# A change to a kernel

A Trainium2 kernel in raw Bass. Each change is traced through the code before it is run; then its result is given, and at the end why.

## The inputs

From the reference program:

~~~python
D_MODEL = 1024
BATCH = 1
SEQ = 1024
DEPTH = 1
DEC_BATCH = 1
DEC_SEQ = 256
PAST_LEN = 128
F32 = jnp.float32
HEAD_DIM = 64
MIX_WIDTH = D_MODEL
N_HEADS_A = MIX_WIDTH // (2 * HEAD_DIM)
WIDTH_A = N_HEADS_A * HEAD_DIM
N_HEADS_B = MIX_WIDTH // (2 * HEAD_DIM)
N_KV_B = N_HEADS_B // 4
WIDTH_B = N_HEADS_B * HEAD_DIM
KV_WIDTH_B = N_KV_B * HEAD_DIM
IN_COLS = 3 * WIDTH_A + WIDTH_B + 2 * KV_WIDTH_B
SPLITS = (WIDTH_A, 2 * WIDTH_A, 3 * WIDTH_A, 3 * WIDTH_A + WIDTH_B, 3 * WIDTH_A + WIDTH_B + KV_WIDTH_B)
DILATED_PATTERNS = ((128, 1), (512, 4), (2048, 16))
ROPE_THETA = 500000.0
ROPE_DIMS_A = HEAD_DIM // 4
AXIAL_THETA = 10000.0
GRID_W = 64
Q_BLOCK = 128
N_GROUPS = 4
EXPERTS_PER_GROUP = 8
N_EXPERTS = N_GROUPS * EXPERTS_PER_GROUP
TOP_K_IN_GROUP = 2
D_EXPERT = D_MODEL // 2
MOE_BLOCK = 128
EPS = 1e-6
NEG = -1e30
kernel_name = 'hybrid_dilated_axial_hmoe_encoder'
_drawn_inputs = setup_inputs
def setup_inputs(seed: int = 0) -> dict:
    key = jax.random.key(seed)
    ks = jax.random.split(key, 26)
    D = D_MODEL
    nrm = jax.random.normal
    return {
        'x_prompt': nrm(ks[0], (BATCH, SEQ, D), F32),
        'x_sample': nrm(ks[1], (DEC_BATCH, DEC_SEQ, D), F32),
        'c_prompt': nrm(ks[2], (BATCH, D), F32),
        'c_sample': nrm(ks[3], (DEC_BATCH, D), F32),
        'ln1_g': 1.0 + 0.05 * nrm(ks[4], (DEPTH, D), F32),
        'ln2_g': 1.0 + 0.05 * nrm(ks[5], (DEPTH, D), F32),
        'w_ada': 0.5 * D ** -0.5 * nrm(ks[6], (DEPTH, D, 6 * D), F32),
        'b_ada': 0.02 * nrm(ks[7], (DEPTH, 6 * D), F32),
        'w_in': D ** -0.5 * nrm(ks[8], (DEPTH, D, IN_COLS), F32),
        'w_out': MIX_WIDTH ** -0.5 * nrm(ks[9], (DEPTH, MIX_WIDTH, D), F32),
        'qn_g': 1.0 + 0.05 * nrm(ks[10], (DEPTH, HEAD_DIM), F32),
        'kn_g': 1.0 + 0.05 * nrm(ks[11], (DEPTH, HEAD_DIM), F32),
        'on_a_g': 1.0 + 0.05 * nrm(ks[12], (DEPTH, WIDTH_A), F32),
        'on_b_g': 1.0 + 0.05 * nrm(ks[13], (DEPTH, WIDTH_B), F32),
        'w_rg': D ** -0.5 * nrm(ks[14], (DEPTH, D, N_GROUPS), F32),
        'b_rg': 0.01 * nrm(ks[15], (DEPTH, N_GROUPS), F32),
        'w_re': D ** -0.5 * nrm(ks[16], (DEPTH, D, N_EXPERTS), F32),
        'b_re': 0.01 * nrm(ks[17], (DEPTH, N_EXPERTS), F32),
        'w1': D ** -0.5 * nrm(ks[18], (DEPTH, N_EXPERTS, D, D_EXPERT), F32),
        'w3': D ** -0.5 * nrm(ks[19], (DEPTH, N_EXPERTS, D, D_EXPERT), F32),
        'w2': D_EXPERT ** -0.5 * nrm(ks[20], (DEPTH, N_EXPERTS, D_EXPERT, D), F32),
        'lnf_g': 1.0 + 0.05 * nrm(ks[21], (D,), F32),
        'w_adaf': 0.5 * D ** -0.5 * nrm(ks[22], (D, 2 * D), F32),
        'b_adaf': 0.02 * nrm(ks[23], (2 * D,), F32),
    }
def setup_inputs(seed=0):
    import zlib
    import numpy as np
    out = dict(_drawn_inputs(seed))
    spreads = {}
    factors = {'ln1_g': 4.974,
     'ln2_g': 3.299,
     'qn_g': 8.0,
     'kn_g': 8.0,
     'on_a_g': 4.43,
     'on_b_g': 4.625,
     'b_rg': 37.895,
     'b_re': 8.0}
    for name, (base, spread) in spreads.items():
        noise = np.random.default_rng([zlib.crc32(name.encode()), seed]).standard_normal(out[name].shape)
        drawn = base * np.exp(spread * noise) if base else spread * noise
        out[name] = jnp.asarray(drawn.astype(out[name].dtype))
    for name, factor in factors.items():
        out[name] = (out[name] * factor).astype(out[name].dtype)
    return out
~~~

## The kernel

This version passes the check below. Parts that the changes do not touch are left out, as marked.

~~~python
from contextlib import ExitStack
import numpy as np
import concourse.bass as bass
from concourse import mybir
F32 = mybir.dt.float32
F32R = mybir.dt.float32r
BF16 = mybir.dt.bfloat16
I32 = mybir.dt.int32
ALU = mybir.AluOpType
ACT = mybir.ActivationFunctionType
AX = mybir.AxisListType
P = 128
D = 1024
KC = D // P
# ... lines 15 to 18 left out
HD = 64
NHA = NHB = 8
NKVB = 2
NKH = NHA + NKVB
WA = NHA * HD
IN_COLS = 3 * WA + WA + 2 * NKVB * HD
EPS = 1e-6
NG, EPG, NE, FE = 4, 8, 32, 512
HALF = 512
SCALE = HD ** -0.5
VW = HD + 1
BW = HD + 2
VA = NHA * VW
WIN = 256
NOV = (2 * T) // P - 1
NBLK = NE + NOV
NRAW, NEXTRA = 12, 8
BLOCKS = [(0, 512), (512, 1024), (1024, 1536), (1536, 2048), (2048, 2304)]
class Steps:
    def __init__(self, eng, sem):
        self.eng, self.sem, self.base, self.n = eng, sem, 0, 0
# ... lines 40 to 46 left out
        self.base, self.n = i * per + self.kept, 0
    def leave(self, times):
        assert self.n == self.per, (self.n, self.per)
        self.base, self.n = self.kept + times * self.per, 0
class Memory:
    def __init__(self, nc, ctx, prefix, retired):
        self.nc, self.ctx, self.prefix, self.owned, self.retired = nc, ctx, prefix, [], retired
        ctx.callback(self.release)
    def release(self):
        self.retired.extend(self.owned)
    def block(self):
        self.clear_retired()
        return self.ctx.enter_context(self.nc.Block())
    def clear_retired(self):
        if self.retired:
            self.nc.clear_and_free_semaphores(self.retired)
            self.retired.clear()
    def sb(self, name, shape, dt=F32):
        return self.ctx.enter_context(self.nc.sbuf_tensor(f"{self.prefix}_{name}", shape, dt))
    def ps(self, name, shape=(P, 512), dt=F32):
        return self.ctx.enter_context(self.nc.psum_tensor(f"{self.prefix}_{name}", list(shape), dt))
    def sem(self, name):
        self.owned.append(self.nc.alloc_semaphore(f"{self.prefix}_{name}"))
        return self.owned[-1]
    def sems(self, name, n):
        return [self.sem(f"{name}{i}") for i in range(n)]
def make_identity(nc, eng, ident, sem):
    eng.memset(ident[:], 0.0).then_inc(sem, 1)
# ... lines 75 to 204 stand in the diff
        ident = m.sb("ident", [P, P])
        ss, ms, rstd = m.sb("ss", [P, 2]), m.sb("ms", [P, 2]), m.sb("rstd", [P, 2])
        ss8, ms8, rs8 = m.sb("ss8", [P, 8]), m.sb("ms8", [P, 8]), m.sb("rs8", [P, 8])
        neghalf, eps = m.sb("neghalf", [P, 8]), m.sb("eps", [P, 8])
        tp = m.ps("tp", (P, D))
        pp = [m.ps(f"pp{n}") for n in range(4)]
        names = ("const_made", "ss_ready", "ms_ready", "rstd_ready", "h_mul", "h_ready", "tp_ready",
                 "hi_ready", "hT_ready", "reduced", "ms8_ready", "rs8_ready", "dve_own")
        (const_made, ss_ready, ms_ready, rstd_ready, h_mul, h_ready, tp_ready, hi_ready, hT_ready, reduced,
         ms8_ready, rs8_ready, dve_own) = (m.sem(n) for n in names)
        proj_ready, copied, squared = m.sems("proj_ready", 5), m.sems("copied", 5), m.sems("squared", 5)
# ... lines 216 to 221 left out
        SCALED = [i for i, (v, _) in enumerate(PARTS) if vectors[v][3] is not None]
        NSLOT = len(PARTS) * KC // KS
        ring = m.sb("ring", [P, NR, KS, CW])
        row, norm_w = m.sb("row", [2, 2, CW]), m.sb("norm_w", [2, CW])
        pm = [m.ps(f"pm{i}", (P, HALF)) for i in range(2)]
        PLACES = [(t, n) for t in range(NT) for n in ((3, 4, 0, 1, 2) if t == LAST else (0, 1, 2, 3, 4))]
        PLACE_OF = {place: g for g, place in enumerate(PLACES)}
        ring_loaded, bias_loaded = m.sems("ring_loaded", NR), m.sems("bias_loaded", 2)
        ring_used, scaled, norm_w_loaded, row_stored = (
# ... lines 231 to 237 stand in the diff
        def order(last):
            return (3, 4, 0, 1, 2) if last else (0, 1, 2, 3, 4)
        stores = [(q_dram, 0, WA), (k_dram, 0, WA), (v_dram, 0, VA), (q_dram, WA, WA)]
        @block.sync
        def _(sp):
            def load_x(t, b):
                sp.dma_start(x[:, b, :], x_all[bass.ts(t, P), :]).then_inc(x_loaded[b], 16)
            def load_rope(t, b):
                sp.dma_start(rope[:, b, :], rope_tab[bass.ts(t, P), :]).then_inc(rope_loaded[b], 16)
# ... lines 247 to 254 left out
            def load_bias(i):
                v, part = PARTS[i]
                _, b, c0, norm = vectors[v]
                cols = slice(c0 + part * CW, c0 + (part + 1) * CW)
                if i >= 2:
                    sp.wait_ge(row_stored, 16 * (i - 1))
                sp.dma_start(row[:, i % 2, :], b[cols].unsqueeze(0).to_broadcast([2, CW])).then_inc(bias_loaded[i % 2], 16)
                if i in SCALED:
                    if SCALED.index(i):
                        sp.wait_ge(scaled, SCALED.index(i))
                    sp.dma_start(norm_w[:], norm[part * CW:(part + 1) * CW].unsqueeze(0).to_broadcast([2, CW])).then_inc(norm_w_loaded, 16)
            def store_row(i):
                v, part = PARTS[i]
                if i in SCALED:
                    sp.wait_ge(scaled, SCALED.index(i) + 1)
# ... lines 270 to 275 stand in the diff
            load_bias(1)
            def body(t, b, u, s_next, last):
                peeled = isinstance(t, int)
                if not peeled or t + 2 < NT:
                    sp.wait_ge(h_ready, t + 1)
# ... lines 281 to 287 stand in the diff
                        load_ring(slot + 1)
                        load_ring(slot + 2)
                    if slot >= 2 and slot % 2 == 0 and slot <= NSLOT:
# ... lines 291 to 293 left out
                    if n == 4:
                        sp.wait_ge(staged[4], t + 2)
                        sp.dma_start(k_dram[bass.ts(t, P), WA:WA + 128], stage[:, 1536:1664]).then_inc(stored[4], 16)
                        sp.dma_start(v_dram[bass.ts(t, P), VA:VA + 128], stage[:, 1664:1792]).then_inc(stored[4], 16)
# ... lines 298 to 303 left out
                    rows = values[:].rearrange("p h d -> p (h d)") if n == 2 else stage[:, PLACE[n]]
                    sp.dma_start(dst[bass.ts(t, P), c:c + w], rows).then_inc(stored[n], 16)
                if not peeled or t + 2 < NT:
                    load_rope(t + 2, b)
            tiles(sp, body)
            for n in range(4):
                sp.wait_ge(stored[n], 16 * (NT + 1))
            sp.wait_ge(stored[4], 32 * (NT + 1))
# ... lines 312 to 330 stand in the diff
                    pool.tensor_tensor(ms8[:, 0:w], ss8[:, 0:w], eps[:, 0:w], ALU.add).then_inc(ms8_ready, 1)
                    pool.wait_ge(ms8_ready, 2 * t + j + 1)
                    pool.tensor_tensor(rs8[:, 0:w], ms8[:, 0:w], neghalf[:, 0:w], ALU.pow).then_inc(rs8_ready, 1)
            tiles(pool, body)
        @block.scalar
# ... lines 336 to 355 stand in the diff
                        act.copy(values[:, :, 0:HD], pp[PLACE_OF[t, n] % 4][:].rearrange("p (h d) -> p h d", d=HD)).then_inc(copied[n], 1)
                    else:
                        act.copy(stage[:, PLACE[n]], pp[PLACE_OF[t, n] % 4][:, 0:hi - lo]).then_inc(copied[n], 1)
                    if n >= 3:
                        w = (512, 128)[n - 3]
                        act.wait_ge(staged[7 - n], t + 1)
                        act.activation(sq[:, 0:w], pp[PLACE_OF[t, n] % 4][:, 0:w], ACT.Square, scale=HD ** -0.5).then_inc(squared[n], 1)
# ... lines 363 to 367 left out
            tiles(act, body)
        @block.vector
        def _(dve):
# ... lines 371 to 380 stand in the diff
                dve.tensor_tensor(hT_lo[:, b].rearrange("p k t -> p (k t)"), tp[:],
                                  hT_hi[:, b].rearrange("p k t -> p (k t)").bitcast(F32), ALU.subtract).then_inc(hT_ready, 1)
            def rope_a(t, b, u, n, last):
                v = stage[:, PLACE[n]].rearrange("p (h d) -> p h d", d=HD)
                a, c = (z[:, 0:128].rearrange("p (h d) -> p h d", d=16) for z in (t1, t1[:, 128:256]))
                cos = rope[:, b, 0:16].unsqueeze(1).to_broadcast([P, 8, 16])
                sin = rope[:, b, 16:32].unsqueeze(1).to_broadcast([P, 8, 16])
                dve.wait_ge(copied[n], t + 2)
                dve.wait_ge(staged[(4, 0)[n]], t + 1 + int(last and n == 0))
                dve.wait_ge(rope_loaded[b], (u + 1) * 16)
# ... lines 391 to 395 left out
            def norm_b(t, b, u, n, last):
# ... lines 397 to 414 left out
                for c in range(2):
                    step = dve.tensor_tensor(s5[:, :, :, c, :], v5[:, :, :, 1 - c, :],
# ... lines 417 to 420 left out
            def take_row(i):
                dve.wait_ge(ring_used, (i + 1) * KC // KS)
                dve.wait_ge(bias_loaded[i % 2], 16 * (i // 2 + 1))
                r = row[:, i % 2, :]
                dve.tensor_tensor(r, r, pm[i % 2][0:2, 0:CW], ALU.add).then_inc(group_added, 1)
                for j in range(1, KS):
                    dve.wait_ge(group_added, KS * i + j)
                    dve.tensor_copy(moved[:], pm[i % 2][32 * j:32 * j + 2, 0:CW]).then_inc(group_moved, 1)
                    dve.wait_ge(group_moved, (KS - 1) * i + j)
                    dve.tensor_tensor(r, r, moved[:], ALU.add).then_inc(group_added, 1)
                if i in SCALED:
# ... lines 432 to 443 stand in the diff
                    if n != 2:
                        (norm_b if n >= 3 else rope_a)(t, b, u, n, last)
                    elif not last:
# ... lines 447 to 449 left out
        def _(pe):
            def transposes(t):
                pe.wait_ge(h_ready, t + 1)
# ... lines 453 to 457 left out
            def modulate(i):
                if i >= NSLOT:
                    return
                part, c = divmod(i, KC // KS)
                pe.wait_ge(ring_loaded[i % NR], 16 * (i // NR + 1))
                if part >= 2 and c == 0:
                    pe.wait_ge(group_added, KS * (part - 1))
                for k in range(KS):
# ... lines 466 to 483 stand in the diff
                                           stop=(k == KC - 1 and a is hT_lo))
# ... lines 485 to 490 stand in the diff
            tiles(pe, body)
class Ahead:
    def __init__(self, m):
        self.raw, self.ident = m.sb("raw", [P, NRAW, D]), m.sb("ident", [P, P])
        self.gain = m.sb("gain", [P, KC])
        self.raw_loaded, self.w_loaded = m.sems("raw_loaded", NRAW), m.sems("w_loaded", KC)
        self.o_loaded, self.x_loaded, self.gain_loaded = m.sems("o_loaded", 2), m.sems("x_loaded", 2), m.sem("gain_loaded")
    def load_weights(self, sp, w_out, on_a_g, on_b_g, x_all):
        half = P // 2
        sp.dma_start(self.gain[0:half, :], on_a_g.rearrange("(p k) -> p k", k=KC)).then_inc(self.gain_loaded, 16)
        sp.dma_start(self.gain[half:P, :], on_b_g.rearrange("(p k) -> p k", k=KC)).then_inc(self.gain_loaded, 16)
# ... lines 502 to 508 left out
def stage_dilated(nc, retired, ahead, kT_b, kL_b, v2_b, parts_b, qT_b, ident_f, ident, fold, q_dram, k_dram, v_dram, count_tab, branches, y_dram):
# ... lines 510 to 516 left out
    with ExitStack() as ctx:
# ... lines 518 to 543 left out
        block = m.block()
# ... lines 545 to 557 left out
        def _(sp):
            def load_heads(hp):
                cols, at = slice(hp * P, (hp + 1) * P), slice(hp % 2 * P, (hp % 2 + 1) * P)
# ... lines 561 to 579 left out
            for h in range(NHA):
# ... lines 581 to 597 left out
                if 1 <= h < NHA - 1:
                    if h == 1:
                        sp.wait_ge(zeros_made, 1)
                    first, end = NE + (h - 1) * NOV // (NHA - 2), NE + h * NOV // (NHA - 2)
# ... lines 602 to 607 left out
        def _(pool):
# ... lines 609 to 612 left out
            for h in range(NHA):
                cols = slice(h % 4 * HD, (h % 4 + 1) * HD)
# ... lines 615 to 629 left out
            for kv in range(NKVB):
                step = pool.tensor_tensor(v2_b[:, :, kv, 1, :], q[:, :, kv * HD:(kv + 1) * HD], v2_b[:, :, kv, 0, :].bitcast(F32),
# ... lines 632 to 634 left out
        def _(act):
            def split_hi(h):
                cols = slice(h % 4 * HD, (h % 4 + 1) * HD)
# ... lines 638 to 640 left out
                for c in range(2):
                    step = act.copy(parts_k[:, h % 2, :, c, :], k[:, :, cols])
# ... lines 643 to 908 left out
        block = m.block()
# ... lines 910 to 918 left out
        def halves(dst, u, hh, half):
            c = NT0 // 2
            if hh is not None:
                return dst[:, u % 2, half * c:(half + 1) * c, hh, :], tp[half][:].rearrange("p (c t) -> p c t", t=P)
            return (dst[:, u % 2, 0:2, 2 * half:2 * half + 2, :], tp[half][:].rearrange("p (h c t) -> p c h t", h=2, t=P))
# ... lines 924 to 1232 left out
        w_hi, w_lo = m.sb("w_hi", [P, KC, D], F32R), m.sb("w_lo", [P, KC, D], F32R)
        ring, ring_loaded, gain, ident = ahead.raw, ahead.raw_loaded, ahead.gain, ahead.ident
        raw_loaded, o_loaded, x_loaded, gain_loaded = ahead.w_loaded, ahead.o_loaded, ahead.x_loaded, ahead.gain_loaded
# ... lines 1236 to 1240 left out
        sq, h2T = m.sb("sq", [P, D]), m.sb("h2T", [P, KC, P])
        ss, ms, rstd = m.sb("ss", [P, 1]), m.sb("ms", [P, 1]), m.sb("rstd", [P, 1])
# ... lines 1243 to 1254 left out
        block = m.block()
# ... lines 1256 to 1270 left out
            def load_mods(s):
                for dst, v in ((g1, 2), (sh2, 3), (a2, 4)):
                    sp.dma_start(dst[:], mods[s, v, :].unsqueeze(0).to_broadcast([P, D])).then_inc(mods_loaded, 16)
# ... lines 1274 to 1297 left out
        def _(pool):
            pool.memset(neghalf[:], -0.5).then_inc(consts, 1)
            pool.memset(eps[:], EPS).then_inc(consts, 1)
            pool.wait_ge(consts, 2)
            def body(t, b, u, s):
                pool.wait_ge(ss_ready, t + 1)
                pool.tensor_tensor(ms[:], ss[:], eps[:], ALU.add).then_inc(ms_ready, 1)
                pool.wait_ge(ms_ready, t + 1)
                pool.tensor_tensor(rstd[:], ms[:], neghalf[:], ALU.pow).then_inc(rstd_ready, 1)
            tiles(pool, body)
# ... lines 1308 to 1458 left out
        before = m.sb("before", [P, NT + 1, NE], BF16)
# ... lines 1460 to 1465 left out
        pp = m.ps("pp", (P, (NT + 1) * NE))
# ... lines 1467 to 1470 left out
        block = m.block()
# ... lines 1472 to 1495 left out
        def _(sp):
            for n in range(NEXTRA):
                w, k = (w2[0], FE // P) if n < NEXTRA // 2 else (w3[1], KC)
                rows = slice(n, n + 1) if n < NEXTRA // 2 else slice(2 * n - NEXTRA, 2 * n - NEXTRA + 2)
                sp.dma_start(extra[:, n, :], w.rearrange("(p k) n -> p k n", k=k)[:, rows, :].rearrange("p k n -> p (k n)")
                             ).then_inc(extra_loaded[n], 16)
        @block.scalar
        def _(act):
            act.wait_ge(subbed, 1)
            act.activation(t4[:], t4[:], ACT.Exp).then_inc(exped, 1)
            act.wait_ge(d_ready, 1)
            act.activation(v2[:], v2[:], ACT.Exp).then_inc(e_ready, 1)
# ... lines 1508 to 1595 left out
        def _(pe):
            pe.wait_ge(consts, CONSTS)
            pe.wait_ge(sel_ready, 1)
            pe.matmul(pp[:], ones[:], before[:].rearrange("p t e -> p (t e)"), start=True, stop=False, skip_group_check=True)
            pe.matmul(pp[:, 0:NT * NE], upper[:], sel[:].rearrange("p t e -> p (t e)"), start=False, stop=True,
                      skip_group_check=True).then_inc(pos_ready, 1)
            for n in range(NCH * NT):
                if n % NT == 0:
                    pe.wait_ge(places_ready, n // NT + 1)
                mm = pe.matmul(tp[:, 0:NB2], at_place[:, n, :], in_blk[:, n, :], start=(n == 0), stop=(n == NCH * NT - 1))
            mm.then_inc(tokens_ready, 1)
def stage_experts(nc, retired, xg, x_loaded, ident, raw, raw_loaded, extra, extra_loaded, tokens, overflow, h2_dram, w1, w3, w2, y_dram):
    FC = FE // P
    CH, NSPL = D, 6
    with ExitStack() as ctx:
        m = Memory(nc, ctx, "exp", retired)
        w_hi, w_lo = m.sb("w_hi", [P, NSPL, CH], F32R), m.sb("w_lo", [P, NSPL, CH], F32R)
# ... lines 1613 to 1615 left out
        hT_hi, hT_lo = m.sb("hT_hi", [P, FC, P], F32R), m.sb("hT_lo", [P, FC, P], F32R)
        y = m.sb("y", [P, D])
        pa, pb, thp = m.ps("pa"), m.ps("pb"), m.ps("thp")
        py, txp = m.ps("py", (P, D)), m.ps("txp", (P, D))
# ... lines 1620 to 1627 left out
        block = m.block()
# ... lines 1629 to 1640 left out
        def experts(eng, body, tail=None):
# ... lines 1642 to 1920 left out
def stage_combine(nc, retired, raw, ident, gates, slots, x1, y_dram, mods, out):
    NY, NM, AHEAD = 3, 3, 4
    with ExitStack() as ctx:
# ... lines 1924 to 1926 left out
        ys, sq, res = m.sb("ys", [P, NY, D + 1]), m.sb("sq", [P, D + 1]), m.sb("res", [P, 2, D])
        ms, rstd, neghalf = m.sb("ms", [P, 2]), m.sb("rstd", [P, 2]), m.sb("neghalf", [P, 1])
# ... lines 1929 to 1931 left out
        (eps_made, half_made, gate_ready, mixed, gated, x2_ready, ms_ready, rstd_ready, scaled, res_ready) = (m.sem(n) for n in names)
        y_loaded = m.sems("y_loaded", NT)
        stored, g2_loaded, last_loaded = m.sems("stored", 2), m.sems("g2_loaded", 2), m.sems("last_loaded", 2)
        block = m.block()
        def seq(t):
            return int(t >= NT0)
        def load_mods(eng, s, which):
            for dst, v in which:
                eng.dma_start(dst[:, s, :], mods[s, v, :].unsqueeze(0).to_broadcast([P, D])).then_inc(
                    (g2_loaded if dst is g2 else last_loaded)[s], 16)
        @block.sync
        def _(sp):
            def store(t):
                sp.wait_ge(res_ready, t + 1)
                sp.dma_start(out[t * P:(t + 1) * P, :], res[:, t % 2, :]).then_inc(stored[t % 2], 16)
            load_mods(sp, 0, [(g2, 5)])
            sp.wait_ge(y_loaded[0], 32)
            load_mods(sp, 0, [(af, 7), (shf, 6)])
            for t in range(NT):
                store(t)
            for b in range(2):
                sp.wait_ge(stored[b], 16 * (NT // 2))
# ... lines 1954 to 1974 left out
        def _(act):
            for t in range(NT):
                for i in range(2):
                    step = act.activation(gate[:, t, i, :], ident[:], ACT.Copy, scale=gates[:, i, t:t + 1])
                step.then_inc(gate_ready, 1)
            act.wait_ge(eps_made, 1)
            for t in range(NT):
                if t == 2:
                    load_mods(act, 1, [(g2, 5), (af, 7), (shf, 6)])
                act.wait_ge(x2_ready, t + 1)
                if t:
                    act.wait_ge(ms_ready, t)
                if t >= 2:
                    act.wait_ge(rstd_ready, t - 1)
                act.activation(sq[:], ys[:, t % NY, :], ACT.Square, scale=D ** -0.5, accum_out=ms[:, t % 2:t % 2 + 1]
                               ).then_inc(ms_ready, 1)
# ... lines 1991 to 2018 left out
        def _(pe):
            for t in range(NT):
                pe.wait_ge(gate_ready, t + 1)
                pe.wait_ge(y_loaded[t], 32)
                if t >= NM:
                    pe.wait_ge(gated, t - NM + 1)
                for c in (0, HALF):
                    for i, y in enumerate((ya, yb)):
                        mm = pe.matmul(mix[t % NM][:, c:c + HALF], gate[:, t, i, :], y[:, t, c:c + HALF], start=(i == 0), stop=(i == 1))
                mm.then_inc(mixed, 1)
def hybrid_encoder_kernel(nc, x_all, c_all, ln1_g, ln2_g, w_ada, b_ada, w_in, w_out, qn_g, kn_g, on_a_g, on_b_g,
                          w_rg, b_rg, w_re, b_re, w1, w3, w2, lnf_g, w_adaf, b_adaf, rope_tab, count_tab, out):
    def scratch(name, shape):
        return nc.dram_tensor(name, shape, F32, kind="Internal").ap()
    mods = scratch("mods", (2, 8, D))
    q, k, v = scratch("q", (T, WA + NHB * HD)), scratch("k", (T, NKH * HD)), scratch("v", (T, VA + NKVB * HD))
    branches = scratch("near", (T, NHA, BW)), scratch("far", (S0, NHA, BW))
# ... lines 2036 to 2047 stand in the diff
    with ExitStack() as ctx:
        m = Memory(nc, ctx, "kv", retired)
        kT, kL, v2 = m.sb("kT", [P, NKVB, T], F32R), m.sb("kL", [P, NKVB, T], F32R), m.sb("v2", [P, NT, NKVB, 2, HD], F32R)
        partsB, qTB = m.sb("parts", [P, NHB, 2, HD], F32R), m.sb("qT", [P, NHB // NKVB, P], F32R)
        ident_f, ident, fold = ahead.ident, m.sb("ident", [P, P], F32R), m.sb("fold", [P, HD])
        stage_dilated(nc, retired, ahead, kT, kL, v2, partsB, qTB, ident_f, ident, fold, q, k, v, count_tab, branches, y)
        stage_grouped(nc, retired, ahead, w_out, on_a_g, on_b_g, x_all, kT, kL, v2, partsB, qTB, ident_f, ident, fold, q, branches, o)
    with ExitStack() as ctx:
        m = Memory(nc, ctx, "route", retired)
# ... lines 2057 to 2060 left out
        with ExitStack() as ring_ctx:
            raw, raw_loaded = ahead.raw, ahead.raw_loaded
# ... lines 2063 to 2066 left out
            xg, x_loaded = beside.sb("xg", [P, 2, D]), beside.sems("x_loaded", 2)
# ... lines 2068 to 2086 left out
def count_table():
# ... lines 2088 to 2090 left out
    key, row = np.arange(WIN)[None, :], np.arange(P)[:, None]
# ... lines 2092 to 2119 left out
~~~

## The check

Each version is built for the chip and then run in the instruction-level simulator with its race detector on. The run must end, and the outputs must be finite and agree with the reference within bounds. A version can fail by a data race, a semaphore race, a deadlock, NaN or inf, wrong values, a read of memory that it has not written, or a refusal by the build. The simulator fills memory that was never written with NaN and refuses most reads of bytes that still belong to an earlier tile.

## Change 1, to the kernel above

~~~diff
--- before.py
+++ after.py
@@ -75,130 +75,28 @@
     eng.wait_ge(sem, 1)
     eng.affine_select(out=ident[:], in_=ident[:], compare_op=ALU.not_equal, fill=1.0, base=0,
                       pattern=[[-1, P]], channel_multiplier=1).then_inc(sem, 1)
-def stage_modulation(nc, retired, w_hi, w_lo, cT, first, x_all, c_all, w_ada, b_ada, ln1_g, w_in, rope_tab, qn_g, kn_g, mods):
-    NR = 10
-    WHALF = IN_COLS // 2
-    NV, NC, NWC = 2, 2 * KC, 2 * KC
-    ON_POOL, ROW_AT = (1, 4, 7, 10), 6
-    ON_DVE = [n for n in range(NWC) if n not in ON_POOL]
-    with ExitStack() as ctx:
-        m = Memory(nc, ctx, "mod", retired)
-        ring = m.sb("ring", [P, NR, WHALF])
-        c_sb, norm_w, row = first.sh1[0:2, :], first.a1[0:2, :], first.x[0:2]
-        ident = m.sb("ident", [2, 2])
-        pc = m.ps("pc")
-        pm = [m.ps(f"pm{i}", [2, D]) for i in range(2)]
-        names = ("c_loaded", "silued", "id_made", "cT_ready", "cT_copied", "ring_used", "hi_ready", "lo_ready", "row_ready",
-                 "scaled", "norm_w_loaded", "row_stored", "pad_made", "pool_lo")
-        (c_loaded, silued, id_made, cT_ready, cT_copied, ring_used, hi_ready, lo_ready, row_ready,
-         scaled, norm_w_loaded, row_stored, pad_made, pool_lo) = (m.sem(n) for n in names)
-        ring_loaded = m.sems("ring_loaded", NR)
-        bias_loaded = m.sems("bias_loaded", 2)
-        def split_low(eng, n, made):
-            k, half = divmod(n, 2)
-            cols = slice(half * WHALF, (half + 1) * WHALF)
-            eng.wait_ge(hi_ready, n + 1)
-            eng.tensor_tensor(w_lo[:, k, cols], ring[:, (NC + n) % NR, :], w_hi[:, k, cols].bitcast(F32), ALU.subtract).then_inc(made, 1)
-        block = m.block()
-        @block.sync
-        def _(sp):
-            sp.dma_start(c_sb[:], c_all).then_inc(c_loaded, 16)
-            for n in range(NC + NWC):
-                if n >= NR:
-                    if n - NR < NC:
-                        sp.wait_ge(ring_used, n - NR + 1)
-                    elif n - NR - NC in ON_POOL:
-                        sp.wait_ge(pool_lo, ON_POOL.index(n - NR - NC) + 1)
-                    else:
-                        sp.wait_ge(lo_ready, ON_DVE.index(n - NR - NC) + 1)
-                k, v = (n % KC, n // KC) if n < NC else divmod(n - NC, 2)
-                w, width = (w_ada, D) if n < NC else (w_in, WHALF)
-                sp.dma_start(ring[:, n % NR, 0:width], w.rearrange("(p k) n -> p k n", k=KC)[:, k, v * width:(v + 1) * width]
-                             ).then_inc(ring_loaded[n % NR], 16)
-            sp.wait_ge(row_stored, 32)
-            first.load_tiles(sp, x_all, rope_tab, qn_g, kn_g)
-            first.load_mods(sp, mods, 0)
-        @block.gpsimd
-        def _(pool):
-            for v in range(NV):
-                pool.dma_start(row[:, v, :], b_ada[v * D:(v + 1) * D].unsqueeze(0).to_broadcast([2, D])).then_inc(bias_loaded[v], 16)
-            pool.dma_start(norm_w[:], ln1_g[:].unsqueeze(0).to_broadcast([2, D])).then_inc(norm_w_loaded, 16)
-            pool.memset(ident[:], 0.0).then_inc(id_made, 1)
-            pool.wait_ge(id_made, 1)
-            pool.affine_select(out=ident[:], in_=ident[:], compare_op=ALU.not_equal, fill=1.0, base=0,
-                               pattern=[[-1, 2]], channel_multiplier=1).then_inc(id_made, 1)
-            pool.wait_ge(row_ready, 1)
-            pool.dma_start(mods[:, 0, :], row[:, 0, :]).then_inc(row_stored, 16)
-            for i, n in enumerate(ON_POOL):
-                if i == 2:
-                    pool.wait_ge(scaled, 1)
-                    pool.dma_start(mods[:, 1, :], row[:, 1, :]).then_inc(row_stored, 16)
-                split_low(pool, n, pool_lo)
-        @block.scalar
-        def _(act):
-            act.wait_ge(c_loaded, 16)
-            act.activation(c_sb[:], c_sb[:], ACT.Silu).then_inc(silued, 1)
-            for n in range(NWC):
-                k, half = divmod(n, 2)
-                i = NC + n
-                act.wait_ge(ring_loaded[i % NR], 16 * (i // NR + 1))
-                act.copy(w_hi[:, k, half * WHALF:(half + 1) * WHALF], ring[:, i % NR, :]).then_inc(hi_ready, 1)
-        @block.vector
-        def _(dve):
-            dve.memset(cT[:], 0.0).then_inc(pad_made, 1)
-            dve.wait_ge(pad_made, 1)
-            dve.wait_ge(cT_ready, 1)
-            dve.tensor_copy(cT[:, 0:2 * KC], pc[:, 0:2 * KC]).then_inc(cT_copied, 1)
-            for n in ON_DVE:
-                if n in (0, ROW_AT):
-                    v = n // ROW_AT
-                    dve.wait_ge(ring_used, (v + 1) * KC)
-                    dve.wait_ge(bias_loaded[v], 16)
-                    dve.tensor_tensor(row[:, v, :], row[:, v, :], pm[v][:], ALU.add).then_inc(row_ready, 1)
-                if n == ROW_AT:
-                    dve.wait_ge(row_ready, 2)
-                    dve.wait_ge(norm_w_loaded, 16)
-                    dve.scalar_tensor_tensor(out=row[:, 1, :], in0=row[:, 1, :], scalar=1.0, in1=norm_w[:], op0=ALU.add, op1=ALU.mult
-                                             ).then_inc(scaled, 1)
-                split_low(dve, n, lo_ready)
-        @block.tensor
-        def _(pe):
-            pe.wait_ge(silued, 1)
-            pe.wait_ge(id_made, 2)
-            for k in range(KC):
-                mm = pe.transpose(pc[:, 2 * k:2 * k + 2], c_sb[:, k:D:KC], ident[:])
-            mm.then_inc(cT_ready, 1)
-            pe.wait_ge(cT_copied, 1)
-            for n in range(NC):
-                v, k = divmod(n, KC)
-                pe.wait_ge(ring_loaded[n % NR], 16 * (n // NR + 1))
-                for j in range(D // HALF):
-                    mm = pe.matmul(pm[v][:, j * HALF:(j + 1) * HALF], cT[:, 2 * k:2 * k + 2], ring[:, n % NR, j * HALF:(j + 1) * HALF],
-                                   start=(k == 0), stop=(k == KC - 1))
-                mm.then_inc(ring_used, 1)
-class First:
-    def __init__(self, m):
-        self.x, self.rope = m.sb("x", [P, 2, D]), m.sb("rope", [P, 2, 160])
-        self.a1, self.sh1, self.gqk = m.sb("a1", [P, D]), m.sb("sh1", [P, D]), m.sb("gqk", [P, 2, HD])
-        self.x_loaded, self.rope_loaded = m.sems("x_loaded", 2), m.sems("rope_loaded", 2)
-        self.mods_loaded = m.sem("mods_loaded")
-    def load_tiles(self, sp, x_all, rope_tab, qn_g, kn_g):
-        for t in range(2):
-            sp.dma_start(self.x[:, t, :], x_all[t * P:(t + 1) * P, :]).then_inc(self.x_loaded[t], 16)
-            sp.dma_start(self.rope[:, t, :], rope_tab[t * P:(t + 1) * P, :]).then_inc(self.rope_loaded[t], 16)
-        sp.dma_start(self.gqk[:, 0, :], qn_g[:].unsqueeze(0).to_broadcast([P, HD])).then_inc(self.mods_loaded, 16)
-        sp.dma_start(self.gqk[:, 1, :], kn_g[:].unsqueeze(0).to_broadcast([P, HD])).then_inc(self.mods_loaded, 16)
-    def load_mods(self, sp, mods, s):
-        sp.dma_start(self.sh1[:], mods[s, 0, :].unsqueeze(0).to_broadcast([P, D])).then_inc(self.mods_loaded, 16)
-        sp.dma_start(self.a1[:], mods[s, 1, :].unsqueeze(0).to_broadcast([P, D])).then_inc(self.mods_loaded, 16)
-def stage_projection(nc, retired, w_hi, w_lo, cT, first, x_all, mods, rope_tab, w_ada, b_ada, w_adaf, b_adaf, ln2_g, lnf_g, q_dram, k_dram, v_dram):
+def stage_projection(nc, retired, x_all, c_all, mods, rope_tab, w_ada, b_ada, w_adaf, b_adaf, ln1_g, ln2_g, lnf_g, qn_g, kn_g, w_in,
+                     q_dram, k_dram, v_dram):
     CW, KS, NR = 256, 4, 2
+    NSLICE = 8
+    PIECES = [(n, k, 2) for n in range(4) for k in range(0, KC, 2)] + [(4, k, 4) for k in range(0, KC, 4)]
+    LOADS = [(0, k, 2) for k in range(0, KC, 2)] + [(n, k, 4) for n in range(1, 4) for k in range(0, KC, 4)] + [(4, 0, KC)]
+    LOW_ON_POOL = [g for g, (n, k, _) in enumerate(PIECES) if n < 4 and k == 6]
+    LOW_ON_DVE = [g for g in range(len(PIECES)) if g not in LOW_ON_POOL]
     with ExitStack() as ctx:
         m = Memory(nc, ctx, "prj", retired)
-        x, rope, a1, sh1, gqk = first.x, first.rope, first.a1, first.sh1, first.gqk
-        x_loaded, rope_loaded, mods_loaded = first.x_loaded, first.rope_loaded, first.mods_loaded
+        with ExitStack() as plain:
+            below = Memory(nc, plain, "plain", retired)
+            plain_hi, raw = below.sb("w_hi", [P, KC, IN_COLS]), below.sb("w_lo", [P, KC, IN_COLS])
+            plain_hT, plain_hL = below.sb("hT_hi", [P, 4, HALF]), below.sb("hT_lo", [P, 2, D])
+        w_hi, w_lo = m.sb("w_hi", [P, KC, IN_COLS], F32R), m.sb("w_lo", [P, KC, IN_COLS], F32R)
+        hT_hi, hT_lo = m.sb("hT_hi", [P, 2, KC, P], F32R), m.sb("hT_lo", [P, 2, KC, P], F32R)
+        cT = m.sb("cT", [P, 2 * KC + 32])
+        x, rope = m.sb("x", [P, 2, D]), m.sb("rope", [P, 2, 160])
+        a1, sh1, gqk = m.sb("a1", [P, D]), m.sb("sh1", [P, D]), m.sb("gqk", [P, 2, HD])
+        x_loaded, rope_loaded = m.sems("x_loaded", 2), m.sems("rope_loaded", 2)
+        mods_loaded = m.sem("mods_loaded")
         h = m.sb("h", [P, D])
-        hT_hi, hT_lo = m.sb("hT_hi", [P, 2, KC, P], F32R), m.sb("hT_lo", [P, 2, KC, P], F32R)
         stage = m.sb("stage", [P, IN_COLS - WA])
         values = m.sb("values", [P, NHA, VW])
         sq, t1 = m.sb("sq", [P, 512]), m.sb("t1", [P, 512])
@@ -231,7 +129,29 @@
             m.sem(n) for n in ("ring_used", "scaled", "norm_w_loaded", "row_stored"))
         moved = m.sb("moved", [2, CW])
         group_added, group_moved = m.sem("group_added"), m.sem("group_moved")
+        gained = plain_hL[:, 1]
+        slices = [ring[:].rearrange("p r k n -> p (r k n)").rearrange("p (k n) -> p k n", n=HALF), plain_hT[:]]
+        slices += [plain_hi[:, 4 * r:4 * r + 4, HALF * at:HALF * (at + 1)] for at in (3, 1, 2) for r in range(2)]
+        bias = [plain_hi[0:1, 2 * v:2 * v + 2, 0:HALF] for v in range(2)]
+        rows1 = [plain_hi[0:1, i, 3 * HALF:4 * HALF] for i in range(4)]
+        summed = [stage[:, 0:512], stage[:, 512:1024], stage[:, 1024:1536], sq[:]]
+        spread, other = t1[:, 0:P], t1[:, P:P + 1]
+        pair, c_sb = m.sb("pair", [1, 32]), sh1[0:2, :]
+        names = ("c_loaded", "silued", "pad_made", "cT_ready", "cT_copied", "spread_made", "pair_made", "first_bias", "gain_loaded",
+                 "slice_used", "summed_kept", "spread_ready", "sh1_kept", "gained_ready", "first_mul", "other_ready", "other_kept", "other_stored",
+                 "a1_made", "w_hi_ready", "w_lo_dve", "w_lo_pool")
+        (c_loaded, silued, pad_made, cT_ready, cT_copied, spread_made, pair_made, first_bias, gain_loaded,
+         slice_used, summed_kept, spread_ready, sh1_kept, gained_ready, first_mul, other_ready, other_kept, other_stored,
+         a1_made, w_hi_ready, w_lo_dve, w_lo_pool) = (m.sem(n) for n in names)
+        slice_loaded, w_loaded = m.sems("slice_loaded", NSLICE), m.sems("w_loaded", len(LOADS))
         block = m.block()
+        def piece(g):
+            n, k, w = PIECES[g]
+            return slice(k, k + w), slice(*BLOCKS[n])
+        def split_low(eng, g, made):
+            ks, cols = piece(g)
+            eng.wait_ge(w_hi_ready, g + 1)
+            eng.tensor_tensor(w_lo[:, ks, cols], raw[:, ks, cols], w_hi[:, ks, cols].bitcast(F32), ALU.subtract).then_inc(made, 1)
         def tiles(eng, body):
             for t in range(NT):
                 body(t, t % 2, t // 2, int(t + 1 >= NT0), t == LAST)
@@ -270,6 +190,25 @@
                 else:
                     sp.wait_ge(group_added, KS * (i + 1))
                 sp.dma_start(mods[:, 2 + v, part * CW:(part + 1) * CW], row[:, i % 2, :]).then_inc(row_stored, 16)
+            sp.dma_start(c_sb, c_all).then_inc(c_loaded, 16)
+            w_vec = w_ada.rearrange("(p k) n -> p k n", k=KC)
+            for i in range(NSLICE):
+                v, r = divmod(i, 2)
+                sp.dma_start(slices[i], w_vec[:, 4 * r:4 * r + 4, v * HALF:(v + 1) * HALF]).then_inc(slice_loaded[i], 16)
+                if i == 1:
+                    load_x(0, 0)
+                    load_rope(0, 0)
+                    sp.dma_start(a1[:], ln1_g[:].unsqueeze(0).to_broadcast([P, D])).then_inc(gain_loaded, 16)
+            w_proj = w_in.rearrange("(p k) n -> p k n", k=KC)
+            for i, (n, k, w) in enumerate(LOADS):
+                ks, cols = slice(k, k + w), slice(*BLOCKS[n])
+                sp.dma_start(raw[:, ks, cols], w_proj[:, ks, cols]).then_inc(w_loaded[i], 16)
+                if i == 5:
+                    load_x(1, 1)
+                    load_rope(1, 1)
+                    sp.dma_start(gqk[:, 0, :], qn_g[:].unsqueeze(0).to_broadcast([P, HD])).then_inc(mods_loaded, 16)
+                    sp.dma_start(gqk[:, 1, :], kn_g[:].unsqueeze(0).to_broadcast([P, HD])).then_inc(mods_loaded, 16)
+            sp.wait_ge(slice_used, 1)
             for i in range(NR):
                 load_ring(i)
             load_bias(0)
@@ -281,7 +220,9 @@
                     load_x(t + 2, b)
                 if peeled and t == NT0 - 2:
                     sp.wait_ge(h_ready, NT0)
-                    first.load_mods(sp, mods, 1)
+                    sp.wait_ge(other_stored, 64)
+                    sp.dma_start(sh1[:], mods[1, 0, :].unsqueeze(0).to_broadcast([P, D])).then_inc(mods_loaded, 16)
+                    sp.dma_start(a1[:], mods[1, 1, :].unsqueeze(0).to_broadcast([P, D])).then_inc(mods_loaded, 16)
                 for n in order(last):
                     slot = PLACE_OF[t, n]
                     if slot % 2 and slot + 2 < NSLOT:
@@ -312,19 +253,39 @@
             sp.wait_ge(row_stored, 16 * len(PARTS))
         @block.gpsimd
         def _(pool):
+            for v in range(2):
+                pool.dma_start(bias[v], b_ada[v * D:(v + 1) * D].rearrange("(o k n) -> o k n", o=1, n=HALF)).then_inc(first_bias, 16)
             pool.memset(neghalf[:], -0.5)
             pool.memset(eps[:], EPS)
             pool.memset(values[:], 1.0)
             make_identity(nc, pool, ident, const_made)
+            pool.memset(pair[:], 0.0).then_inc(pair_made, 1)
+            pool.wait_ge(pair_made, 1)
+            pool.memset(pair[0:1, 0:2], 1.0).then_inc(pair_made, 1)
+            pool.memset(t1[:, 0:P + 1], 0.0).then_inc(spread_made, 1)
+            for j in range(KS):
+                pool.wait_ge(spread_made, 2 * j + 1)
+                pool.affine_select(out=spread, in_=spread, compare_op=ALU.not_equal, fill=1.0, base=-32 * j,
+                                   pattern=[[0, P]], channel_multiplier=1).then_inc(spread_made, 1)
+                pool.affine_select(out=other, in_=other, compare_op=ALU.not_equal, fill=1.0, base=-32 * j - 1,
+                                   pattern=[[0, 1]], channel_multiplier=1).then_inc(spread_made, 1)
             def rstd_of(t, b):
                 pool.wait_ge(ss_ready, t + 1)
                 pool.tensor_tensor(ms[:, b:b + 1], ss[:, b:b + 1], eps[:, 0:1], ALU.add).then_inc(ms_ready, 1)
                 pool.wait_ge(ms_ready, t + 1)
                 pool.tensor_tensor(rstd[:, b:b + 1], ms[:, b:b + 1], neghalf[:, 0:1], ALU.pow).then_inc(rstd_ready, 1)
             rstd_of(0, 0)
+            split_low(pool, LOW_ON_POOL[0], w_lo_pool)
+            pool.wait_ge(other_kept, 4)
+            for i in range(4):
+                v, half = divmod(i, 2)
+                pool.dma_start(mods[1:2, v, half * HALF:(half + 1) * HALF], rows1[i]).then_inc(other_stored, 16)
             def body(t, b, u, s_next, last):
                 if not last:
                     rstd_of(t + 1, 1 - b)
+                if t == 0:
+                    for g in LOW_ON_POOL[1:]:
+                        split_low(pool, g, w_lo_pool)
                 for j in range(2):
                     w = (8, NKVB)[j]
                     pool.wait_ge(reduced, 2 * t + j + 1)
@@ -336,20 +297,50 @@
         def _(act):
             def square(t, b, u):
                 act.wait_ge(x_loaded[b], (u + 1) * 16)
-                if not isinstance(t, int) or t:
+                if t:
                     act.wait_ge(tp_ready, t)
                 act.activation(h[:], x[:, b, :], ACT.Square, scale=D ** -0.5, accum_out=ss[:, b:b + 1]).then_inc(ss_ready, 1)
             def split_hi(t, b):
                 act.wait_ge(tp_ready, t + 1)
                 act.copy(hT_hi[:, b].rearrange("p k t -> p (k t)")[:, 0:HALF], tp[:, 0:HALF])
                 act.copy(hT_hi[:, b].rearrange("p k t -> p (k t)")[:, HALF:D], tp[:, HALF:D]).then_inc(hi_ready, 1)
+            def split_w(g):
+                n, k, _ = PIECES[g]
+                ks, cols = piece(g)
+                act.wait_ge(w_loaded[max(i for i, load in enumerate(LOADS) if load[0] == n and load[1] <= k)], 16)
+                act.wait_ge(slice_used, (1, 6, 8, 4, 1)[n])
+                if n == 3:
+                    act.wait_ge(other_stored, 64)
+                act.copy(w_hi[:, ks, cols], raw[:, ks, cols]).then_inc(w_hi_ready, 1)
+            def keep_sum(i):
+                act.wait_ge(slice_used, 2 * i + 2)
+                act.copy(summed[i], pp[i][:]).then_inc(summed_kept, 1)
+            def keep_shift(half):
+                act.wait_ge(spread_ready, half + 1)
+                act.copy(sh1[:, half * HALF:(half + 1) * HALF], pm[half][:]).then_inc(sh1_kept, 1)
+            act.wait_ge(c_loaded, 16)
+            act.activation(c_sb, c_sb, ACT.Silu).then_inc(silued, 1)
             square(0, 0, 0)
+            keep_sum(0)
+            act.wait_ge(cT_ready, 1)
+            keep_sum(1)
+            keep_shift(0)
+            keep_shift(1)
+            keep_sum(2)
+            keep_sum(3)
+            for g in range(3):
+                split_w(g)
             split_hi(0, 0)
+            split_w(3)
             def body(t, b, u, s_next, last):
                 if not last:
                     square(t + 1, 1 - b, u + b)
                 for n in order(last):
                     lo, hi = BLOCKS[n]
+                    if t == 0:
+                        for g, (block_of, _, _) in enumerate(PIECES):
+                            if block_of == n + 1:
+                                split_w(g)
                     act.wait_ge(proj_ready[n], t + 1)
                     act.wait_ge(stored[n], (t + 1) * (16 if n < 4 else 32))
                     if n == 2:
@@ -371,10 +362,12 @@
             own = Steps(dve, dve_own)
             def make_h(t, b, u, s):
                 dve.wait_ge(rstd_ready, t + 1)
-                dve.wait_ge(mods_loaded, 64 + 32 * s)
+                dve.wait_ge(a1_made, 2)
+                if s:
+                    dve.wait_ge(mods_loaded, 64)
                 dve.scalar_tensor_tensor(out=h[:], in0=x[:, b, :], scalar=rstd[:, b:b + 1], in1=a1[:], op0=ALU.mult,
                                          op1=ALU.mult).then_inc(h_mul, 1)
-                dve.wait_ge(h_mul, t + 1)
+                dve.wait_ge(h_mul, t)
                 dve.tensor_tensor(h[:], h[:], sh1[:], ALU.add).then_inc(h_ready, 1)
             def split_lo(t, b):
                 dve.wait_ge(hi_ready, t + 1)
@@ -432,12 +425,52 @@
                     dve.wait_ge(group_added, KS * (i + 1))
                     dve.wait_ge(norm_w_loaded, 16 * (SCALED.index(i) + 1))
                     dve.scalar_tensor_tensor(out=r, in0=r, scalar=1.0, in1=norm_w[:], op0=ALU.add, op1=ALU.mult).then_inc(scaled, 1)
-            make_h(0, 0, 0, 0)
+            def halves(z):
+                return [z[:, i * HALF:(i + 1) * HALF] for i in range(2)]
+            dve.memset(cT[:], 0.0).then_inc(pad_made, 1)
+            dve.wait_ge(pad_made, 1)
+            dve.wait_ge(cT_ready, 1)
+            dve.tensor_copy(cT[:, 0:2 * KC], pm[0][:, 0:2 * KC]).then_inc(cT_copied, 1)
+            dve.wait_ge(rstd_ready, 1)
+            dve.wait_ge(gain_loaded, 16)
+            dve.scalar_tensor_tensor(out=gained, in0=x[:, 0, :], scalar=rstd[:, 0:1], in1=a1[:], op0=ALU.mult, op1=ALU.mult
+                                     ).then_inc(gained_ready, 1)
+            dve.wait_ge(slice_used, 3)
+            for half in range(2):
+                dve.wait_ge(other_ready, half + 1)
+                dve.tensor_copy(rows1[half], pp[half][0:1, :]).then_inc(other_kept, 1)
+            dve.wait_ge(gained_ready, 1)
+            dve.wait_ge(ss_ready, 1)
+            for half in range(2):
+                to = halves(h[:])[half]
+                dve.wait_ge(spread_ready, 3 + half)
+                dve.scalar_tensor_tensor(out=to, in0=pm[half][:], scalar=1.0, in1=halves(gained)[half], op0=ALU.add, op1=ALU.mult
+                                         ).then_inc(first_mul, 1)
+                dve.wait_ge(first_mul, half + 1)
+                dve.wait_ge(sh1_kept, half + 1)
+                step = dve.tensor_tensor(to, to, halves(sh1[:])[half], ALU.add)
+            step.then_inc(h_ready, 1)
+            for g in LOW_ON_DVE[:2]:
+                split_low(dve, g, w_lo_dve)
             split_lo(0, 0)
+            split_low(dve, LOW_ON_DVE[2], w_lo_dve)
+            for half in range(2):
+                dve.wait_ge(other_ready, 3 + half)
+                dve.scalar_tensor_tensor(out=rows1[2 + half], in0=pp[2 + half][0:1, :], scalar=1.0, in1=halves(a1[0:1])[half],
+                                         op0=ALU.add, op1=ALU.mult).then_inc(other_kept, 1)
+            dve.wait_ge(other_kept, 4)
+            for half in range(2):
+                g = halves(a1[:])[half]
+                dve.scalar_tensor_tensor(out=g, in0=pm[half][:], scalar=1.0, in1=g, op0=ALU.add, op1=ALU.mult).then_inc(a1_made, 1)
+            dve.wait_ge(mods_loaded, 32)
             def body(t, b, u, s_next, last):
                 if not last:
                     make_h(t + 1, 1 - b, u + b, s_next)
                 for n in order(last):
+                    if t == 0:
+                        for g in LOW_ON_DVE:
+                            if PIECES[g][0] == n + 1:
+                                split_low(dve, g, w_lo_dve)
                     slot = PLACE_OF[t, n]
                     if slot and slot % 2 == 0 and slot <= NSLOT:
                         take_row(slot // 2 - 1)
@@ -466,18 +499,70 @@
                     j = 2 * (c * KS + k)
                     mm = pe.matmul(pm[part % 2][32 * k:32 * k + 32, 0:CW], cT[:, j:j + 32], ring[:, i % NR, k, :], start=(c == 0), stop=(c == 1))
                 mm.then_inc(ring_used, 1)
+            def vector_slice(i):
+                v, r = divmod(i, 2)
+                pe.wait_ge(slice_loaded[i], 16)
+                for j in range(KS):
+                    k = 4 * r + j
+                    mm = pe.matmul(pp[v][32 * j:32 * j + 32, :], cT[:, 2 * k:2 * k + 32], slices[i][:, j, :],
+                                   start=(r == 0 and j > 0), stop=(r == 1))
+                mm.then_inc(slice_used, 1)
+            def spread_vector(i):
+                pe.wait_ge(summed_kept, i + 1)
+                if i < 2:
+                    pe.wait_ge(cT_copied, 1)
+                else:
+                    pe.wait_ge(sh1_kept, i - 1)
+                pe.matmul(pm[i % 2][:], spread, summed[i], start=True, stop=True).then_inc(spread_ready, 1)
+            def other_vector(i):
+                pe.matmul(pp[i][0:1, :], other, summed[i], start=True, stop=True).then_inc(other_ready, 1)
             pe.wait_ge(const_made, 2)
+            pe.wait_ge(silued, 1)
+            for k in range(KC):
+                mm = pe.transpose(pm[0][:, 2 * k:2 * k + 2], c_sb[:, k:D:KC], ident[0:2, 0:2])
+            mm.then_inc(cT_ready, 1)
+            pe.wait_ge(pair_made, 2)
+            pe.wait_ge(first_bias, 32)
+            for i in range(4):
+                pe.matmul(pp[i][0:32, :], pair[:], bias[i // 2][:, i % 2, :], start=True, stop=False)
+            pe.wait_ge(cT_copied, 1)
+            pe.wait_ge(spread_made, 2 * KS + 1)
+            vector_slice(0)
+            vector_slice(1)
+            vector_slice(2)
+            vector_slice(3)
+            spread_vector(0)
+            spread_vector(1)
+            other_vector(0)
+            other_vector(1)
+            vector_slice(4)
+            vector_slice(5)
+            vector_slice(6)
+            spread_vector(2)
+            vector_slice(7)
+            spread_vector(3)
             transposes(0)
+            other_vector(2)
+            other_vector(3)
             for n in range(5):
                 pe.sem_inc(bank_read[n], 1)
+            at = {(n, k): g for g, (n, k, _) in enumerate(PIECES)}
             def body(t, b, u, s_next, last):
                 pe.wait_ge(hT_ready, t + 1)
                 for n in order(last):
                     lo, hi = BLOCKS[n]
+                    if t == 0 and n < 4:
+                        pe.wait_ge(other_kept, n + 1)
                     if PLACE_OF[t, n] >= 4:
                         t0, n0 = PLACES[PLACE_OF[t, n] - 4]
                         pe.wait_ge(bank_read[n0], t0 + 2)
                     for k in range(KC):
+                        if t == 0 and (n, k) in at:
+                            g = at[n, k]
+                            if g in LOW_ON_POOL:
+                                pe.wait_ge(w_lo_pool, LOW_ON_POOL.index(g) + 1)
+                            else:
+                                pe.wait_ge(w_lo_dve, LOW_ON_DVE.index(g) + 1)
                         for a, w in ((hT_hi, w_hi), (hT_hi, w_lo), (hT_lo, w_hi)):
                             mm = pe.matmul(pp[PLACE_OF[t, n] % 4][:, 0:hi - lo], a[:, b, k, :], w[:, k, lo:hi],
                                            start=(k == 0 and w is w_hi and a is hT_hi),
@@ -485,6 +570,8 @@
                     mm.then_inc(proj_ready[n], 1)
                     if n == 2 and not last:
                         transposes(t + 1)
+                    if PLACE_OF[t, n] == 1:
+                        pe.wait_ge(a1_made, 2)
                     if PLACE_OF[t, n] % 2:
                         modulate(PLACE_OF[t, n] - 1)
                         modulate(PLACE_OF[t, n])
@@ -2036,12 +2123,7 @@
     o, h2 = scratch("o", (T, D)), scratch("h2", (T, D))
     y = scratch("y", (NBLK * P, D))
     retired = []
-    with ExitStack() as ctx:
-        m = Memory(nc, ctx, "in", retired)
-        w_hi, w_lo = m.sb("w_hi", [P, KC, IN_COLS], F32R), m.sb("w_lo", [P, KC, IN_COLS], F32R)
-        cT, first = m.sb("cT", [P, 2 * KC + 32]), First(m)
-        stage_modulation(nc, retired, w_hi, w_lo, cT, first, x_all, c_all, w_ada, b_ada, ln1_g, w_in, rope_tab, qn_g, kn_g, mods)
-        stage_projection(nc, retired, w_hi, w_lo, cT, first, x_all, mods, rope_tab, w_ada, b_ada, w_adaf, b_adaf, ln2_g, lnf_g, q, k, v)
+    stage_projection(nc, retired, x_all, c_all, mods, rope_tab, w_ada, b_ada, w_adaf, b_adaf, ln1_g, ln2_g, lnf_g, qn_g, kn_g, w_in, q, k, v)
     late = ExitStack()
     held = Memory(nc, late, "ahead", retired)
     ahead = Ahead(held)
~~~

### Trace

1. Hunks in order.
 - Hunk 1: `stage_modulation` and `First` go. `stage_projection` now owns `w_hi`, `w_lo`, `hT_hi`, `hT_lo`, `cT`, `x`, `rope`, `a1`, `sh1`, `gqk`. F32 tensors of a closed context (`plain_hi`, `raw`, `plain_hT`, `plain_hL`) lie under them.
 - Hunk 2: `slices`, `bias`, `rows1`, `summed`, `spread`, `other`, `pair`, 22 named semaphores, 8 `slice_loaded`, 11 `w_loaded`, `piece`, `split_low`.
 - Hunks 3 and 4: sync loads; the second sequence's `sh1`/`a1` loads wait on `other_stored`.
 - Hunk 5: Pool bias DMAs, `pair`, `spread`, `other`, four low pieces, stores of `rows1`.
 - Hunk 6: ScalarE `split_w`, `keep_sum`, `keep_shift`.
 - Hunks 7 and 8: VectorE `make_h` waits, first tile's `h`, `rows1`, `a1`.
 - Hunks 9 and 10: TensorE bias matmuls, `vector_slice`, `spread_vector`, `other_vector`, in banks `pp[0..3]` and `pm[0..1]`.
 - Hunk 11: the call.

2. Aliases. Both contexts allocate 8*2304*4 = 73,728 bytes twice, then 8,192 twice, in the same order, so `plain_hi` matches `w_hi`, `raw` matches `w_lo`, `plain_hT` matches `hT_hi` and `plain_hL` matches `hT_lo`. Slice 0 is `ring` (2048 elements), slice 1 is `plain_hT`, slices 2,3 use columns 1536:2048, slices 4,5 use 512:1024, slices 6,7 use 1024:1536. `bias` uses row 0, k 0..3, columns 0:512.

3. Space. The live set before, in this stage, already had `w_hi`, `w_lo`, `cT`, the `First` buffers, `hT_hi`, `hT_lo` and `ring`. The growth is `pair`, 32*4 = 128 bytes. The growth is small.

4. Can `split_w` overwrite a slice still being read? Its waits are `(1, 6, 8, 4, 1)[n]`. Block 0 holds only `bias`, read by matmuls issued before slice 0, and matmuls complete in program order, so 1 suffices. Block 1 holds slices 4,5: 6. Block 2 holds 6,7: 8. Block 3 holds 2,3: 4, and it also waits `other_stored` 64 because `rows1` lies there. `rows1` is itself written after `dve.wait_ge(slice_used, 3)`, when slice 2 (k 0..3) has been consumed. Closed.

5. Pool's constants. `spread_made` is 1 after the memset, then j=0 waits 1 and reaches 3, j=1 waits 3, j=3 waits 7 and reaches 9. TensorE waits `2 * KS + 1` = 9. `spread` holds ones on partitions 0,32,64,96, and `other` on 1,33,65,97. All other partitions carry 0, so the spread product multiplies every row of `summed` by 0 or 1; every row must therefore be finite.

6. Who writes those rows? `keep_sum` does `act.copy(summed[i], pp[i][:])`, reading all 128 partitions. The bias matmul, `pe.matmul(pp[i][0:32, :], pair[:], ...)`, has a 32-column stationary operand `pair` [1,32] and fills partitions 0..31. Partitions 32..127 depend on `vector_slice`.

7. `vector_slice(0)`, v=0, r=0. At j=1, k=1 the output is `pp[0][32:64, :]`, 32 partitions by 512. The stationary operand is `cT[:, 2 * k:2 * k + 32]` = `cT[:, 2:34]`, 128 by 32. The moving operand is `slices[0][:, 1, :]`, 128 by 512. The Trainium skill's TensorE page gives the matmul as `lhsT.T @ rhs`, so this product is 32 by 512, and the output names 32 partitions. Do the two sides agree for every j? At j=0 it is `pp[0][0:32]` with `cT[:, 0:32]`; at the last trip, slice 7, v=3, r=1, j=3, k=7, it is `pp[3][96:128]` with `cT[:, 14:46]`. All 32 matmuls name 32 output partitions for 32 stationary columns.

8. Can this be an accepted form? `modulate` keeps both sides equal: `pm[...][32 * k:32 * k + 32, 0:CW]` with `cT[:, j:j + 32]`. The removed stage paired `[2, D]` banks with `cT[:, 2 * k:2 * k + 2]`. `other_vector` pairs `pp[i][0:1]` with `other` [P,1], and the transposes pair 128 partitions with `c_sb[:, k:D:KC]`, 128 columns. `vector_slice` agrees as well. The padded width of `cT`, 16 + 32 = 48, covers a 32-column operand (14+32 = 46). A shape check on the operands has 32 against 32.

9. Accumulation. The bias matmul has `start=True` on quadrant 0 of each bank; `start=(r == 0 and j > 0)` starts quadrants 1..3 separately and adds to quadrant 0. The Trainium skill's PSUM page says the clear covers only the bank's quadrants that the matmul writes, so the bias bits survive. Closed.

10. Bank reuse. `pm[0]` receives the transposes; `spread_vector(0)` waits `cT_copied` 1. `spread_vector(2)` waits `sh1_kept` 1 and `spread_vector(3)` waits 2. `other_vector(0)` overwrites `pp[0]` after `summed_kept` reached 2. In tile 0, block n waits `other_kept` n+1 before rewriting `pp[n]`. The first `modulate` waits `a1_made` 2, after VectorE's last read of `pm`. Closed.

11. `h` and counts. Tile 0 no longer increments `h_mul`; `make_h(1)` makes it 1 and waits 1. The last tile waits its own index. `mods_loaded` is 32 from `gqk`, then 64 after the two reloads, matching `dve.wait_ge(mods_loaded, 64)`. `h` is written by VectorE after `ss_ready` 1, so ScalarE's square is done.

12. `rows1[2 + half]` reads the raw `a1` before its update, which waits `other_kept` 4. The sync reload of `a1` follows `h_ready` of the last tile of the first sequence, and VectorE's `a1` readers precede it. Closed.

13. Deadlock. `PIECES` gives block 0 g 0..3 and `LOW_ON_POOL` = 3,7,11,15. Pool waits `w_hi_ready` 4, made by `split_w(3)` after `split_hi(0, 0)`, which needs `tp_ready` 1, which needs VectorE's first `h_ready`. VectorE's g 0,1 need ScalarE's first copies only, which precede `split_hi`. Pool then waits `other_kept` 4, made by VectorE from `other_ready` 4, issued after `transposes(0)`. ScalarE's block 3 split, at n=2, waits `other_stored` 64, which Pool issues before its `body`. Pool's g 15 needs that split, reached once projections 0 and 1 finish, and those need g 3 and g 7. No cycle appears in the printed lines.

14. Weighing. The ordering of the aliases, banks and counters holds where printed. The one doubt left is step 7: whether the build takes the operands of `vector_slice`, 32 output partitions against 32 stationary columns. It is met while the instruction is built, so the forecast is a refusal by the build.

Verdict before the run: the build refuses it (chance of passing: 5 in 100).

### Result

The version passed the check. It also gave the right result on a Trainium2 chip.

## Why change 1 passed

A near version failed with a semaphore race:

~~~text
SemaphoreRace: SP (I-3616) increments semaphore 153:dil_k_loaded0 from 0 to 16 but is not ordered after Pool (I-3612), which cleared it: on hardware the increment may land before that and be discarded.
~~~

From that version to this one:

~~~diff
--- before.py
+++ after.py
@@ -81,4 +81,5 @@
     NSLICE = 8
     PIECES = [(n, k, 2) for n in range(4) for k in range(0, KC, 2)] + [(4, k, 4) for k in range(0, KC, 4)]
+    LOADS = [(0, k, 2) for k in range(0, KC, 2)] + [(n, k, 4) for n in range(1, 4) for k in range(0, KC, 4)] + [(4, 0, KC)]
     LOW_ON_POOL = [g for g, (n, k, _) in enumerate(PIECES) if n < 4 and k == 6]
     LOW_ON_DVE = [g for g in range(len(PIECES)) if g not in LOW_ON_POOL]
@@ -143,5 +144,5 @@
          slice_used, summed_kept, spread_ready, sh1_kept, gained_ready, first_mul, other_ready, other_kept, other_stored,
          a1_made, w_hi_ready, w_lo_dve, w_lo_pool) = (m.sem(n) for n in names)
-        slice_loaded, w_loaded = m.sems("slice_loaded", NSLICE), m.sems("w_loaded", len(PIECES))
+        slice_loaded, w_loaded = m.sems("slice_loaded", NSLICE), m.sems("w_loaded", len(LOADS))
         block = m.block()
         def piece(g):
@@ -200,8 +201,8 @@
                     sp.dma_start(a1[:], ln1_g[:].unsqueeze(0).to_broadcast([P, D])).then_inc(gain_loaded, 16)
             w_proj = w_in.rearrange("(p k) n -> p k n", k=KC)
-            for g in range(len(PIECES)):
-                ks, cols = piece(g)
-                sp.dma_start(raw[:, ks, cols], w_proj[:, ks, cols]).then_inc(w_loaded[g], 16)
-                if g == 7:
+            for i, (n, k, w) in enumerate(LOADS):
+                ks, cols = slice(k, k + w), slice(*BLOCKS[n])
+                sp.dma_start(raw[:, ks, cols], w_proj[:, ks, cols]).then_inc(w_loaded[i], 16)
+                if i == 5:
                     load_x(1, 1)
                     load_rope(1, 1)
@@ -305,7 +306,7 @@
                 act.copy(hT_hi[:, b].rearrange("p k t -> p (k t)")[:, HALF:D], tp[:, HALF:D]).then_inc(hi_ready, 1)
             def split_w(g):
-                n, _, _ = PIECES[g]
+                n, k, _ = PIECES[g]
                 ks, cols = piece(g)
-                act.wait_ge(w_loaded[g], 16)
+                act.wait_ge(w_loaded[max(i for i, load in enumerate(LOADS) if load[0] == n and load[1] <= k)], 16)
                 act.wait_ge(slice_used, (1, 6, 8, 4, 1)[n])
                 if n == 3:
@@ -2126,5 +2127,4 @@
     late = ExitStack()
     held = Memory(nc, late, "ahead", retired)
-    held.clear_retired()
     ahead = Ahead(held)
     with ExitStack() as ctx:
~~~

The pairing that the forecast doubted is in the printed line: `vector_slice` pairs `pp[v][32 * j:32 * j + 32, :]` with `cT[:, 2 * k:2 * k + 32]`, 32 columns for 32 rows. The build accepted this line, and the check reported no read of unwritten rows. The 32-column operand writes all 32 rows of a quadrant. The zeros of `spread` and `other` drop every row of `summed` except the first two of each quadrant, provided that all rows are finite.

The near version broke at semaphore reuse. It called `held.clear_retired()` after the projection stage and before `Ahead(held)`. That call runs `clear_and_free_semaphores`, so the numbers were free when the dilated stage allocated its own. The message names number 153 as `dil_k_loaded0`: SP's increment is not ordered after Pool's clear. With `retired` already emptied, the later `m.block()` had nothing to clear.

Without the call, the projection's numbers stay retired until the dilated stage's `m.block()`, whose first act is `self.clear_retired()`. Its semaphores are allocated before that and so take other numbers. Keeping both sets alive costs numbers out of the 256 on the core, of which some are reserved. `len(LOADS)` is 11 where `len(PIECES)` is 18, which saves 7; that this made room is likely, not run. The rule comes from the message: when a number is reused, its new user's increment must be ordered after the clear of its semaphore.

The trace in hindsight. Step 7 has the operand of `vector_slice` as it is printed, `cT[:, 2 * k:2 * k + 32]`, and its widths agree. Step 14 went wrong: it forecast a refusal although the widths agree. That forecast had no printed rule or message behind it, and the build did not refuse.

No step visited semaphore retirement: `release`, `clear_retired` and `block` in `Memory`, beside the call site where a whole stage and its context were removed. Nor did any step check the map from 18 pieces to 11 loads. It holds: block 1's piece at k = 2 waits load 4 and its piece at k = 6 waits load 5. Block 4's two pieces wait load 10.

To carry over. When a change merges or removes stages, check for each semaphore number where it is cleared and freed, and whether a later stage can allocate it and increment it without being ordered after that clear. Before forecasting a refusal from an operand mismatch, check in the printed line that the widths differ, and find the rule or message that says the build refuses it; without both, the forecast is a guess.
